# A change to a kernel

A Trainium2 kernel in Tile. Each change is traced through the code before it is run; then its result is given, and at the end why.

## The inputs

From the reference program:

~~~python
D_MODEL = 1024
BATCH = 1
SEQ = 256
DEPTH = 1
GRID_W = 64
CTX_LEN = 256
MLA_HEADS = 8
MLA_NOPE = 64
MLA_ROPE = 32
MLA_QK = MLA_NOPE + MLA_ROPE
MLA_V = 64
Q_LORA = 384
KV_LORA = 256
NA_HEADS = 8
NA_DIM = 64
NA_WIN_H = 8
NA_WIN_W = 16
MIX_WIDTH = MLA_HEADS * MLA_V + NA_HEADS * NA_DIM
Q_COLS = Q_LORA + NA_HEADS * NA_DIM
KV_COLS = KV_LORA + MLA_ROPE + 2 * NA_HEADS * NA_DIM
N_GROUPS = 4
EXPERTS_PER_GROUP = 4
N_EXPERTS = N_GROUPS * EXPERTS_PER_GROUP
TOP_K_IN_GROUP = 2
D_EXPERT = 512
Q_BLOCK = 128
ROPE_THETA = 10000.0
NORM_EPS = 1e-6
MASK_VALUE = -1e30
CHUNK = 64
D_MIX = D_MODEL
HEAD_DIM = 64
N_HEADS_A = 8
N_HEADS_B = 8
D_A = N_HEADS_A * HEAD_DIM
D_B = N_HEADS_B * HEAD_DIM
SG_BLOCK = 128
D_FF = 2816
CONV_W = 3
EPS = 1e-6
D_IN = 2 * D_A + 3 * D_B + N_HEADS_B
_drawn_inputs = setup_inputs
def setup_inputs(seed=0):
    out = dict(first_inputs(seed))
    for name, value in second_inputs(seed + 1).items():
        if name != "x":
            out[name + "_2"] = value
    return out
def setup_inputs(seed=0):
    import zlib
    import numpy as np
    out = dict(_drawn_inputs(seed))
    spreads = {}
    factors = {'b_mod': 2.728,
     'norm_attn_g': 8.0,
     'norm_ffn_g': 4.956,
     'q_a_norm_g': 8.0,
     'kv_a_norm_g': 8.0,
     'na_rel_bias': 4.467,
     'b_router_group': 8.0,
     'b_router_expert': 8.0,
     'norm_mix_g_2': 3.508,
     'sg_ln_g_2': 7.938,
     'norm_ffn_g_2': 11.191,
     'b_conv_2': 22.955,
     'norm_final_g_2': 21.554,
     'sg_b_2': 3.254}
    for name, (base, spread) in spreads.items():
        noise = np.random.default_rng([zlib.crc32(name.encode()), seed]).standard_normal(out[name].shape)
        drawn = base * np.exp(spread * noise) if base else spread * noise
        out[name] = __import__('jax').numpy.asarray(drawn.astype(out[name].dtype))
    for name, factor in factors.items():
        out[name] = (out[name] * factor).astype(out[name].dtype)
    return out
~~~

## The kernel

This version passes the check below. Parts that the changes do not touch are left out, as marked.

~~~python
import math
from contextlib import ExitStack
import numpy as np
import concourse.bass as bass
import concourse.tile as tile
from concourse import mybir
F32 = mybir.dt.float32
F32R = mybir.dt.float32r
I32 = mybir.dt.int32
AF = mybir.ActivationFunctionType
OP = mybir.AluOpType
AX = mybir.AxisListType
PSUM = bass.MemoryType.PSUM
P = 128
D = 1024
KD = 8
T = 256
# ... lines 18 to 20 left out
CAP = 64
# ... lines 22 to 24 left out
class Cols:
    def __init__(self):
        self.at, self.parts, self.n = {}, [], 0
    def add(self, name, a):
        a = np.asarray(a)
        if a.shape[0] < P:
            a = np.concatenate([a, np.zeros((P - a.shape[0],) + a.shape[1:], a.dtype)])
        a = a.reshape(P, -1)
        self.at[name] = (self.n, self.n + a.shape[1])
        self.parts.append(a)
        self.n += a.shape[1]
    def array(self):
        return np.ascontiguousarray(np.concatenate(self.parts, axis=1))
def _consts():
    c, ca, cz = Cols(), Cols(), Cols()
    f = np.float32
    c.add("ident", np.eye(P, dtype=f))
    t = np.arange(P)
    c.add("sel", (t[:, None] % 32 == np.arange(2)[None, :]).astype(f))
    c.add("before", (t[:, None] < t[None, :]).astype(f))
    s = np.arange(T)
    cz.add("upto0", (t[:, None] <= s[None, :]).astype(f))
    cz.add("upto1", (t[:, None] + P <= s[None, :]).astype(f))
    cz.add("causal", np.where(t[None, :] <= t[:, None], 0.0, NEG).astype(f))
    cz.add("pick", -(t[:, None] % 32 == np.arange(8)[None, :]).astype(f))
    q = np.arange(P) % 64
    k = np.arange(64)
    st = np.clip(q - 8, 0, 48)
    ok = (k[None, :] >= st[:, None]) & (k[None, :] < st[:, None] + 16)
    ca.add("win", np.where(ok, 0.0, NEG).astype(f))
    half = 16
    inv = (f(10000.0) ** (-np.arange(0, half, 2, dtype=f) / f(half))).astype(f)
    pos = np.arange(T)
    ang = np.concatenate([(pos // 64).astype(f)[:, None] * inv, (pos % 64).astype(f)[:, None] * inv], axis=1)
    cos, sin = np.cos(ang).astype(f), np.sin(ang).astype(f)
    ca.add("cos", cos.reshape(2, P, 16).transpose(1, 0, 2))
# ... lines 61 to 66 stand in the diff
    v = np.asarray(v).reshape(-1, P)
    return v.T
def _mmaj(w):
    k, m = w.shape[0] // P, w.shape[1] // P
    a = w.reshape(k, P, m, P).transpose(2, 1, 0, 3).reshape(m, P, k * P)
# ... lines 72 to 77 left out
def _pad(a):
    return np.concatenate([a, np.zeros((P, 2048 - a.shape[1]), a.dtype)], axis=1)[None]
# ... lines 80 to 91 left out
PRE_LAG = 2
DECAY_AT = ['', '', 't', 'c', '', 'd0', 'd4', '']
WARM_Z = 8
NORM_AT = (0, 2)
ATTEND = ['d2 s0 g1 g0 s1', 'd6 g2 g3', 's2', 's3', '', '', '', '']
# ... lines 97 to 103 stand in the diff
         "B6 C5 B7 A7 C6 C7")
MANUAL = {mybir.EngineType.PE}
WPB = 2
RAW = 4
BIG = 13
def layout(i):
    g = {k: np.asarray(v) for k, v in i.items()}
# ... lines 111 to 116 stand in the diff
    v.add("b_mod", _col(g["b_mod"][0]))
    for n in ("norm_attn_g", "q_a_norm_g", "norm_ffn_g", "kv_a_norm_g", "norm_mix_g_2", "norm_ffn_g_2"):
        v.add(n, _col(g[n][0]))
    v.add("final_norm_g", _col(g["final_norm_g"]))
# ... lines 121 to 124 left out
    br = np.concatenate([g["b_router_group"][0], g["b_router_expert"][0]])
    v.add("b_router", np.broadcast_to(br, (P, 20)))
# ... lines 127 to 129 left out
    out["vec"] = v.array()
    VEC_AT.update(v.at)
    out["xT"] = np.ascontiguousarray(g["x"][0].T.reshape(KD, P, T).transpose(1, 0, 2))
    out["cT"] = np.ascontiguousarray(g["ctx"][0].T.reshape(KD, P, T).transpose(1, 0, 2))
# ... lines 134 to 136 left out
    out["wmod"] = np.ascontiguousarray(np.concatenate([m1, m23], axis=0))
# ... lines 138 to 145 left out
        _pad(np.concatenate([q2, kr2], axis=1)),
# ... lines 147 to 155 left out
    out["wA"] = np.ascontiguousarray(np.concatenate(wa, axis=0))
    rb = np.pad(g["na_rel_bias"][0][:, 4:11].transpose(1, 0, 2), ((0, 0), (0, 0), (48, BW - 48 - 31)))
    out["relb"] = np.tile(rb.reshape(1, -1), (64, 1))
    we = np.empty((NE, 6, P, 2048), np.float32)
# ... lines 160 to 162 left out
    out["wE"] = we
# ... lines 164 to 174 left out
    ]
    out["wC"] = np.ascontiguousarray(np.concatenate(wc, axis=0))
    out["sgw"] = np.ascontiguousarray(g["sg_w_2"][0].transpose(2, 0, 1))
    out["sgb"] = np.ascontiguousarray(g["sg_b_2"][0])
# ... lines 179 to 185 stand in the diff
    mm = nc.tensor.matmul
    dbg = dbg or {}
    def dump(name, ap):
        if name in dbg:
            nc.sync.dma_start(dbg[name], ap)
    with ExitStack() as top:
        def pool(st, name, bufs=1, side="left", **kw):
            return st.enter_context(tc.tile_pool(name=name, bufs=bufs, side=side, reuse_waits="tile", **kw))
        cp = pool(top, "cp")
        pool(top, "gapW").tile([P, 16], F32, name="gapW")
        wp = pool(top, "wp", bufs=WPB)
        pool(top, "gapH").tile([P, 16], F32, name="gapH")
        ho = pool(top, "ho")
        rawp = pool(top, "rawp", bufs=RAW, side="right")
        psp = top.enter_context(tc.tile_pool(name="psp", bufs=8, space=PSUM))
        top.enter_context(tc.manual_schedule(engines=MANUAL))
        X = cp.tile([P, KD, T], F32, name="X")
        V = cp.tile([P, vec.shape[1]], F32, name="V")
        C = cp.tile([P, consts.shape[1]], F32, name="C")
        vcut, ccut = vat["norm_attn_g"][1], cat["sel"][1]
        nc.sync.dma_start(V[:, :vcut], vec[:, :vcut])
        nc.sync.dma_start(X, xT)
        nc.gpsimd.dma_start(C[:, :ccut], consts[:, :ccut])
# ... lines 209 to 211 left out
        def warm(func, after_):
            follow(nc.scalar.activation(junk, eps, func), after_)
# ... lines 214 to 220 left out
        def cst(name):
            a, b = cat[name]
            return C[:, a:b]
        ident = cst("ident")
# ... lines 225 to 233 left out
        after = [None]
        hold = []
        def follow(d, e):
            tc.add_manual_dep(d.ins, e.ins.name, order_only, reason="first things first")
# ... lines 238 to 242 left out
        def pieces(n, cuts):
            return [(n * i // cuts, n * (i + 1) // cuts) for i in range(cuts)]
        def load(src, n=2048, pl=None, cuts=1):
            t = (pl or rawp).tile([P, 2048], F32, name=nm_("raw"), tag="raw")
            for a, b in pieces(n, cuts):
                queue(nc.sync.dma_start(t[:, a:b], src[:, a:b]))
            return t
        splitpools = [wp]
        turn = [0]
        def split(src, n=2048, pl=None):
            return halves(load(src, n, pl), n)
        def halves(raw, n=2048, slots=None, step=1024, on=None):
            out = []
            for a in range(0, n, step):
                b = min(a + step, n)
                if slots is None:
                    pl = splitpools[turn[0] % len(splitpools)]
                    turn[0] += 1
                    hl = pl.tile([P, 2048], F32R, name=nm_("w"), tag="w")
                else:
                    hl = slots.tile([P, 2048], F32R, name=nm_("whl"), tag="raw")
                h, l = hl[:, :1024], hl[:, 1024:]
                hc = nc.scalar.copy(h[:, : b - a], raw[:, a:b])
                after[0] = (on or nc.vector).tensor_sub(l[:, : b - a], raw[:, a:b], h[:, : b - a])
                if hold:
# ... lines 268 to 270 left out
                    follow(hc, g[0])
                    follow(after[0], g[1])
                out.append((h, l))
            return out
        def pairhl(name):
            return (ho.tile([P, KD, T], F32R, name=name + "H", tag="tH"), ho.tile([P, KD, T], F32R, name=name + "L", tag="tL"))
# ... lines 277 to 281 left out
        def moe_chunk(i):
            p, r = divmod(i, 12)
            return wE[2 * p + r % 2, r // 2]
        def square_sum(acc_, m, src, pl, tag):
            if m == 0:
                nc.scalar.activation(acc_, src, AF.Square)
            else:
                sq = pl.tile([P, acc_.shape[-1]], F32, name=nm_("sq"), tag=tag)
                return nc.scalar.activation(sq, src, AF.Square), nc.vector.tensor_add(acc_, acc_, sq)
        def rstd_cols(sums, n, col):
# ... lines 292 to 295 left out
            return nc.scalar.activation(col, pc[:, :nb], AF.Sqrt, bias=eps, scale=1.0 / n), nc.vector.reciprocal(col, col)
        def spread(col):
            nb = col.shape[-1]
            pb = bank()
            for b in range(nb):
                mm(pb[:, b * P:(b + 1) * P], col[:, b:b + 1].to_broadcast([P, P]), ident, start=True, stop=True)
            return pb
        sr = ExitStack()
        with ExitStack() as sa:
            ap = pool(sa, "ap")
            big = pool(sr, "big", bufs=BIG, side="right")
            def bigt(shape, name, dt=F32):
                n = int(np.prod(shape[1:]))
                t = big.tile([P, 2048], dt, name=name, tag="raw")
                t = t[:shape[0], :n]
                if len(shape) == 3:
                    return t.rearrange("p (a b) -> p a b", a=shape[1])
                if len(shape) == 4:
                    return t.rearrange("p (a b c) -> p a b c", a=shape[1], b=shape[2])
                return t
# ... lines 316 to 349 left out
            with ExitStack() as sp:
# ... lines 351 to 376 left out
                col = pp.tile([P, 4], F32, name="colA")
# ... lines 378 to 397 left out
                def gemv(c):
                    raw = mraw[c] if c in mraw else load(wmod[c])
# ... lines 400 to 422 left out
                def ready_w(group):
                    c = {"A": 0, "B": 3, "C": 4}[group]
                    raw = wraw[c] if c in wraw else load(wA[c])
# ... lines 426 to 548 left out
            lexp = [None]
# ... lines 550 to 553 left out
                pt = ar.tile([P, 512], F32, name=nm_("P"), tag="P", bufs=LEAD + 1)
# ... lines 555 to 558 left out
            class Unit:
# ... lines 560 to 579 left out
                def turn(self):
                    pt = bank()
                    for kb in range(4):
                        nc.tensor.transpose(pt[:, kb * P:(kb + 1) * P], self.p[:, kb * P:(kb + 1) * P], ident)
                    self.pS = ar.tile([P, 512], F32, name=nm_("pS"), tag="pS", bufs=4)
                    nc.scalar.copy(self.pS, pt)
            def values(ua, ub):
                pair, b, na = ua.pair, ua.b, ua.na
                tb = slice(b * P, (b + 1) * P)
# ... lines 589 to 597 left out
            def attend(na, fills, every, extra):
# ... lines 599 to 604 left out
                for i, u in enumerate(us):
# ... lines 606 to 627 left out
            def ukv_v(b):
                ps = bank()
                tb = slice(b * P, (b + 1) * P)
# ... lines 631 to 635 left out
            def uq(g):
                ws_ = halves(load(wA[10 + g], 1152), 1152, step=768)
                for b in range(2):
                    pqs[b, g] = bank()
                    tb = slice(b * P, (b + 1) * P)
# ... lines 641 to 646 left out
            def uq_rope(b, g):
                cb = cs[:, b:b + 1].to_broadcast([P, 4, 16])
                sb_ = sn[:, b:b + 1].to_broadcast([P, 4, 16])
                qt = ar.tile([P, 4, 96], F32, name=nm_("qt"), tag="qt", bufs=2)
# ... lines 651 to 653 left out
                for lo, ca, cb_, op in ((64, cb, sb_, OP.subtract), (80, sb_, cb, OP.add)):
                    ta = ar.tile([P, 4, 16], F32, name=nm_("ta"), tag="ta", bufs=1)
                    tb_ = ar.tile([P, 4, 16], F32, name=nm_("tb"), tag="tb", bufs=1)
# ... lines 657 to 661 left out
            def uq_turn(b, g):
                pt = bank()
                for j in range(4):
                    nc.tensor.transpose(pt[:96, j * P:(j + 1) * P], qts[b, g][:, j], ident)
                gates.append(nc.scalar.activation(QM[:, 4 * g:4 * g + 4, b * P:(b + 1) * P], pt[:96].rearrange("p (j t) -> p j t", j=4), AF.Copy,
                                                  scale=96 ** -0.5))
            ukv = []
            def fill(what):
                for w in what.split():
# ... lines 671 to 677 left out
                    else:
                        if not ukv:
                            ukv.extend(split(wA[9]))
# ... lines 681 to 694 left out
            bigB = [None]
# ... lines 696 to 698 left out
            def moe_next():
                i = moe_q[0]
                moe_q[0] += 1
                n = i - len(KIND)
# ... lines 703 to 709 stand in the diff
                    tc.add_manual_dep(d.ins, (used[n] if n >= 0 else moe_gate[0]).ins.name, complete, reason="prefetch")
                return t
            w_raw = {c: load(wA[c]) for c in (12, 13)}
            w_raw.update({c: load(wA[c]) for c in (14, 15)})
            ws = {}
            def w_out_tile(c0, ks, m, then=None):
# ... lines 716 to 719 left out
                for i, k in enumerate(ks):
                    s = slice((m % 2) * 512 + i * P, (m % 2) * 512 + (i + 1) * P)
                    mm3(ps[:, :T], (h[:, s], l[:, s]), (oH[:, k], oL[:, k]), i == 0, i == 3)
                nc.vector.scalar_tensor_tensor(X[:, m], ps[:, :T], mod2[:, m:m + 1], X[:, m], op0=OP.mult, op1=OP.add)
# ... lines 724 to 734 left out
        sb = ExitStack()
        bp = pool(sb, "bp")
        br = pool(sb, "br", bufs=2)
        bigB.append(pool(sb, "bigB", bufs=3))
# ... lines 739 to 744 stand in the diff
        ws[14], ws[15] = halves(w_raw[14]), halves(w_raw[15], slots=bigB[-1])
        wr = vv("w_router").rearrange("p (k n) -> p k n", n=20)
        wrG = sgt[:, 0:160].rearrange("p (k n) -> p k n", n=20)
        nc.vector.tensor_mul(wrG, wr, G2.unsqueeze(2).to_broadcast([P, KD, 20]))
        wrS = sgt[:, 160:320].rearrange("p (k n) -> p k n", n=20)
        nc.vector.tensor_mul(wrS, wr, mod2[:, 8:16].unsqueeze(2).to_broadcast([P, KD, 20]))
# ... lines 751 to 753 left out
        tks = {}
        acc2 = mix[:, 0:T]
        sqs = [mix[:, T:2 * T], mix[:, 2 * T:3 * T]]
# ... lines 757 to 778 left out
        for g in range(2):
            for b in range(2):
                tks[g, b] = bank()
                for k in range(4):
                    nc.tensor.transpose(tks[g, b][:, k * P:(k + 1) * P], X[:, 4 * g + k, b * P:(b + 1) * P], ident)
        ready.extend(moe_next() for _ in range(len(KIND) - moe_q[0]))
        dump("x1", X)
        with sb:
            def small(shape, name, dt=F32):
                return bp.tile([P] + shape, dt, name=name)
            def bc(ap_, n):
                return ap_.unsqueeze(len(ap_.shape)).to_broadcast(list(ap_.shape) + [n])
            col = small([2], "colB")
            for b in range(2):
                sq_ = nc.scalar.activation(col[:, b:b + 1], lgs[b][:, 32:33], AF.Sqrt, bias=eps, scale=1.0 / D)
            warm(AF.Exp, sq_)
            nc.vector.reciprocal(col, col)
            L, ex = [sgt[:, o:o + 40].rearrange("p (b g j) -> p b g j", b=2, j=4) for o in (320, 360)]
            for b in range(2):
                nc.vector.scalar_tensor_tensor(L[:, b].rearrange("p g j -> p (g j)"), lgs[b][:, 0:20], col[:, b:b + 1], lg0, op0=OP.mult, op1=OP.add)
            gF = vv("final_norm_g")
            nc.vector.tensor_mul(gFM, gF, vv("norm_mix_g_2"))
            prio = cst("prio").rearrange("p (b g j) -> p b g j", b=2, j=4)
            mx_ = small([2, 5], "mx_")
# ... lines 803 to 812 stand in the diff
            oh = small([2, 5, 4], "oh")
            nc.vector.tensor_tensor(oh, e1, bc(mx_, 4), op=OP.is_equal)
            d2 = small([2, 5, 4], "d2")
            nc.vector.scalar_tensor_tensor(d2, oh, NEG, L, op0=OP.mult, op1=OP.add)
            mx2 = small([2, 5], "mx2")
            nc.vector.tensor_reduce(mx2, d2, axis=AX.X, op=OP.max)
            nc.vector.tensor_tensor(e1, d2, bc(mx2, 4), op=OP.is_equal)
            nc.vector.tensor_mul(e1, e1, prio)
            nc.vector.tensor_reduce(mx2, e1, axis=AX.X, op=OP.max)
            nc.vector.tensor_tensor(e1, e1, bc(mx2, 4), op=OP.is_equal)
# ... lines 823 to 825 left out
            sel = small([2, 4, 4], "sel")
            nc.vector.tensor_mul(sel, top, bc(goh, 4))
            self_ = sel.rearrange("p b g j -> p (b g j)")
            sel = sel.rearrange("p b g j -> p b (g j)")
            rk = bank()
            mm(rk[:, 0:32], cst("before"), self_, start=True, stop=False)
            mm(rk[:, 16:32], ones, sel[:, 0], start=False, stop=True)
            place = small([2, 16], "place")
            nc.vector.scalar_tensor_tensor(place, sel, -1000.0, rk[:, 0:32].rearrange("p (b n) -> p b n", b=2), op0=OP.mult, op1=OP.add)
# ... lines 835 to 847 stand in the diff
            nc.vector.tensor_reduce(den[:, :, 0:1], ex[:, :, 0:1], axis=AX.X, op=OP.add)
            nc.vector.reciprocal(den, den)
            cw = small([2, 4], "cw")
# ... lines 851 to 857 stand in the diff
                mm(rk2[:, 0:16], ones, sel[:, 1], start=False, stop=True)
                most = small([1], "most")
                nc.vector.tensor_reduce(most, rk2[:, 0:16], axis=AX.X, op=OP.max)
                nc.vector.tensor_copy(mosti, most)
                over = d2.rearrange("p b g j -> p (b g j)")[:, :32].rearrange("p (b n) -> p b n", b=2)
                nc.vector.scalar_tensor_tensor(over, place, float(CAP) - 1000.0, comb, op0=OP.is_ge, op1=OP.mult)
                ovT = sgt[:16, :T]
                ot = bank()
                for b in range(2):
                    nc.tensor.transpose(ot[:16, b * P:(b + 1) * P], over[:, b], ident)
                nc.vector.tensor_copy(ovT, ot[:16, :T])
                nc.gpsimd.dma_start(ovD, ovT)
                dump("comb", comb)
            mosti = small([1], "mosti", I32)
            ovD = tc.dram_tile([16, T], F32, name="ovD")
            pend = None
            def combine(yH, yL, ST, then=None):
                for m in range(KD):
# ... lines 876 to 878 left out
                    mm(o, yH[:, m * P:(m + 1) * P], ST, start=True, stop=False)
                    mm(o, yL[:, m * P:(m + 1) * P], ST, start=False, stop=True)
                    if m % 2 == 1:
                        for mi in (m - 1, m):
                            e = nc.vector.scalar_tensor_tensor(X[:, mi], ps[:, (mi % 2) * T:(mi % 2 + 1) * T], mod2[:, 24 + mi:25 + mi], X[:, mi],
                                                               op0=OP.mult, op1=OP.add)
# ... lines 885 to 893 left out
            YY = bigt([P, 2, D], "YY", F32R)
            yH, yL = YY[:, 0], YY[:, 1]
            def affine(dst, src, k, on_vector):
                if on_vector:
                    nc.vector.tensor_scalar(dst, src, G2[:, k:k + 1], mod2[:, 8 + k:9 + k], op0=OP.mult, op1=OP.add)
                else:
                    nc.scalar.activation(dst, src, AF.Identity, scale=G2[:, k:k + 1], bias=mod2[:, 8 + k:9 + k])
# ... lines 901 to 910 stand in the diff
            for p in range(8):
                def pairmm(ps, c0):
                    for hf in range(2):
                        wa, wb = next_pair()
                        for kk in range(4):
                            k = 4 * hf + kk
                            s = slice(kk * 512, (kk + 1) * 512)
                            la = mm(ps[0:64], XE[:, k, 0:64], wa[:, s], start=k == 0, stop=k == KD - 1)
                            lb = mm(ps[64:128], XE[:, k, 64:128], wb[:, s], start=k == 0, stop=k == KD - 1)
                        freed(la, lb)
                if p == 1:
                    late_routing()
                pg = bank()
# ... lines 924 to 937 stand in the diff
                pairmm(pu, 2)
                if 0 < p < 7:
                    combine(*pend)
                sg = sgt
                nc.scalar.activation(sg, pg, AF.Silu)
                hd = sgt.rearrange("p (f t) -> p f t", f=4)
                for hf in range(2):
                    o = slice(hf * 256, hf * 256 + 256)
                    nc.vector.scalar_tensor_tensor(sg[:, o], sg[:, o], wt, pu[:, o], op0=OP.mult, op1=OP.mult)
                for hf in range(2):
                    o = slice(hf * 256, hf * 256 + 256)
                    pt = bank()[:, :256]
                    for i in range(2):
                        nc.tensor.transpose(pt[:, i * P:(i + 1) * P], hd[:, 2 * hf + i], ident)
                    nc.scalar.copy(sg[:, o], pt)
                if p < 7:
                    slots_of(p + 1)
                    gather(p + 1)
                pd = [bank(), bank()]
                for hf in range(2):
                    wa, wb = next_pair()
                    for ff in range(2):
                        f = 2 * hf + ff
                        for n in range(2):
                            s = slice(ff * D + n * 512, ff * D + (n + 1) * 512)
# ... lines 963 to 965 left out
                for n in range(2):
                    o = slice(n * 512, (n + 1) * 512)
                    ylast = (nc.scalar.copy(yH[:, o], pd[n]), nc.vector.tensor_sub(yL[:, o], pd[n], yH[:, o]))
                pend = (yH, yL, ST)
                if p == 2:
                    n_most = nc.values_load(mosti[0:1, 0:1], min_val=0, max_val=T)
                if p == 6:
                    last[0] = None
# ... lines 974 to 983 stand in the diff
                        with tc.For_i(0, NE, 1) as e:
                            nc.gpsimd.dma_start(cr, ovD[bass.ds(e, 1)].to_broadcast([P, T]))
                            def dload(c):
                                t = fw[c % 2]
                                nc.sync.dma_start(t, wE[bass.ds(e, 1), c].rearrange("o p n -> p (o n)"))
                                return t
                            wg = [dload(0), dload(1)]
                            for f in range(4):
                                pg = bank()
                                for k in range(KD):
                                    s = slice((k % 4) * 512 + f * P, (k % 4) * 512 + (f + 1) * P)
# ... lines 995 to 997 left out
                            for f in range(4):
                                pu = bank()
                                for k in range(KD):
                                    s = slice((k % 4) * 512 + f * P, (k % 4) * 512 + (f + 1) * P)
# ... lines 1002 to 1005 left out
                            for m in range(KD):
                                ps = bank()
                                for f in range(4):
                                    s = slice((f % 2) * D + m * P, (f % 2) * D + (m + 1) * P)
                                    mm(ps[:, :T], wd[f // 2][:, s], hid[:, f], start=f == 0, stop=f == 3)
                                nc.vector.scalar_tensor_tensor(X[:, m], ps[:, :T], mod2[:, 24 + m:25 + m], X[:, m], op0=OP.mult, op1=OP.add)
            hH, hL = pairhl("z")
            pre = []
            raw0 = load(wC[0], cuts=2)
            hlast = list(ylast)
            def pre_high(i):
                hl = wp.tile([P, 2048], F32R, name=nm_("w"), tag="w")
                pre.append((hl[:, :1024], hl[:, 1024:]))
                return nc.scalar.copy(pre[i][0], raw0[:, i * 1024:(i + 1) * 1024])
            def pre_low(i, on):
                return on.tensor_sub(pre[i][1], raw0[:, i * 1024:(i + 1) * 1024], pre[i][0])
            def operands(k, e):
                if k in PRE_AT:
                    follow(pre_high(PRE_AT.index(k)), hlast[0])
                follow(e, hlast[1])
                hlast[0] = nc.scalar.activation(hH[:, k], X[:, k], AF.Copy, scale=gFM[:, k:k + 1])
# ... lines 1027 to 1031 left out
            for i, on in enumerate((nc.vector, nc.gpsimd)):
                low = pre_low(i, on)
                if i == 0:
                    follow(low, hlast[1])
                    hlast[1] = low
            for k in range(KD):
                if k in ON_POOL:
                    xg = sqs[ON_POOL.index(k) % 2]
                    nc.gpsimd.tensor_mul(xg, X[:, k], gFM[:, k:k + 1].to_broadcast([P, T]))
                    nc.gpsimd.tensor_sub(hL[:, k], xg, hH[:, k])
                else:
                    d = nc.vector.scalar_tensor_tensor(hL[:, k], X[:, k], gFM[:, k:k + 1], hH[:, k], op0=OP.mult, op1=OP.subtract)
                    follow(d, hlast[1])
# ... lines 1045 to 1049 left out
        with ExitStack() as sc:
            rawC = pool(sc, "rawC", bufs=2, side="right")
            wpC = pool(sc, "wpC", bufs=2, side="right")
            splitpools[:] = [wpC, wpC, wp, wp]
# ... lines 1054 to 1056 left out
            cr = pool(mst, "cr1", bufs=2)
            seq = [rawp, rawp, rawC, rawp, rawp, rawC]
            wq = [0]
            def csplit(i):
# ... lines 1061 to 1063 left out
                return split(wC[i], pl=seq[wq[0] % 6])
            def proj2_pair(wa, wb, lag):
                ps = [bank(), bank()]
                for _, i, k in sorted([(k, 0, k) for k in range(KD)] + [(k + lag, 1, k) for k in range(KD)]):
                    h, l = (wa, wb)[i]
                    s = slice(k * P, (k + 1) * P)
# ... lines 1070 to 1077 left out
            def proj2(hl):
                ps = bank()
                h, l = hl
                for k in range(KD):
                    s = slice(k * P, (k + 1) * P)
                    mm3(ps[:, :T], (h[:, s], l[:, s]), (hH[:, k], hL[:, k]), k == 0, k == KD - 1)
                return ps
            def tokproj(c0, meanwhile={}):
                pw = [bank(), bank()]
                for c in range(2):
                    ch = csplit(c0 + c)
                    for kk in range(4):
                        k = 4 * c + kk
                        h, l = ch[kk // 2]
                        s = slice((kk % 2) * 512, (kk % 2 + 1) * 512)
                        for b in range(2):
                            tb = slice(b * P, (b + 1) * P)
# ... lines 1095 to 1099 left out
            nc.gpsimd.dma_start(lnr, sgln[0:1].to_broadcast([P, 512]))
            sbr = mx.tile([P, 4, P], F32, name="sbr")
            sbv = sgb.rearrange("(j two) t -> two j t", two=2)
            for r in range(2):
                nc.gpsimd.dma_start(sbr[64 * r:64 * r + 64], sbv[r:r + 1].to_broadcast([64, 4, P]))
            sw = mx.tile([P, 8, P], F32, name="sw")
            nc.gpsimd.dma_start(sw, sgw)
            nc.gpsimd.memset(sw[64:128, :, 0:64], 0.0)
            CZ = mx.tile([P, constsZ.shape[1]], F32, name="CZ")
            nc.gpsimd.dma_start(CZ, constsZ)
# ... lines 1110 to 1120 left out
            def squares(k):
                sq = acc2 if k == 0 else dec.rearrange("p a b -> p (a b)")[:, (k % 6) * 512:(k % 6 + 1) * 512].rearrange("p (a b) -> p a b", a=2)
                nc.scalar.activation(sq[:, 0], X[:, k], AF.Square)
                nc.scalar.activation(sq[:, 1], X[:, k], AF.Square, scale=gF[:, k:k + 1])
# ... lines 1125 to 1133 left out
            for k in range(KD):
                s = slice(k * 8, (k + 1) * 8)
# ... lines 1136 to 1140 left out
            def norms():
# ... lines 1142 to 1145 left out
                nc.vector.tensor_scalar(r1c, pc[:, 0:2], 1.0 / D, EPS, op0=OP.mult, op1=OP.add)
# ... lines 1147 to 1208 left out
            def gate_tok(pw):
                for b in range(2):
                    nc.scalar.activation(va[:, b * 8:(b + 1) * 8].rearrange("p g d -> p (g d)"), pw[b], AF.Gelu,
                                         scale=rzc[:, b:b + 1])
                st = mx.tile([P, 16], F32, name="st")
# ... lines 1214 to 1301 left out
            for b in range(2):
                nc.scalar.activation(vb[:, b], pw[b], AF.Copy, scale=rzc[:, b:b + 1])
            wt = csplit(10) + csplit(11)
            pss = [bank() for _ in range(4)]
            def w_out_part(i, part):
                h, l = wt[i]
                for k in range(4 * part, 4 * part + 4):
                    s = slice(k * P, (k + 1) * P)
# ... lines 1310 to 1315 left out
            for k in range(KD):
                nc.vector.scalar_tensor_tensor(X[:, k], X[:, k], gF[:, k:k + 1], r1, op0=OP.mult, op1=OP.mult)
# ... lines 1318 to 1321 left out
            for c in range(0, 4, 2):
                if c:
                    wt = csplit(10 + c) + csplit(11 + c)
                    pss = [bank() for _ in range(4)]
                for i in range(4):
# ... lines 1327 to 1331 left out
                    flast = (nc.scalar.activation(fH[:, m], X[:, m], AF.Copy, scale=gN[:, m:m + 1]),
                             nc.vector.scalar_tensor_tensor(fL[:, m], X[:, m], gN[:, m:m + 1], fH[:, m], op0=OP.mult, op1=OP.subtract))
# ... lines 1334 to 1339 left out
            for k in range(KD):
                for b in range(2):
                    mm(yo[b][k // 4][:, (k % 4) * P:(k % 4 + 1) * P], X[:, k, b * P:(b + 1) * P], ident, start=k % 4 == 0, stop=False)
# ... lines 1343 to 1345 left out
            sq_ = nc.scalar.activation(colD, pc[:, 0:2], AF.Sqrt, bias=eps, scale=1.0 / D)
# ... lines 1347 to 1350 left out
            cr = pool(sc, "cr2", bufs=2)
            pool(sc, "gapD").tile([P, 16], F32, name="gapD")
            wpD = pool(sc, "wpD", bufs=4)
            hH, hL = fH, fL
            rD = cc.tile([P, T], F32, name="rD")
            gfr = cc.tile([P, D], F32, name="gfr")
            nc.gpsimd.dma_start(gfr, gfin[0:1].to_broadcast([P, D]))
            wcv = vv("w_conv").rearrange("p (j n) -> p j n", j=3)
            bcv = vv("b_conv")
            def ff_up(i):
# ... lines 1361 to 1366 left out
                for v, ps in enumerate(pss):
                    n = i + NF * v
                    a = cr.tile([P, T], F32, name=f"a{i}{v}", tag="a", bufs=6)
                    t = cr.tile([P, T], F32, name=f"t{i}{v}", tag="t", bufs=4)
                    nc.vector.tensor_mul(t, ps[:, :T], rD)
                    nc.scalar.activation(a, t, AF.Identity, bias=bcv[:, n:n + 1], scale=wcv[:, 2, n:n + 1])
                    nc.vector.scalar_tensor_tensor(a[:, 1:], t[:, 0:T - 1], wcv[:, 1, n:n + 1], a[:, 1:], op0=OP.mult, op1=OP.add)
                    nc.vector.scalar_tensor_tensor(a[:, 2:], t[:, 0:T - 2], wcv[:, 0, n:n + 1], a[:, 2:], op0=OP.mult, op1=OP.add)
# ... lines 1375 to 1379 left out
                mH = cr.tile([P, T], F32R, name=f"mH{i}", tag="mH", bufs=3)
                mL = cr.tile([P, T], F32R, name=f"mL{i}", tag="mL", bufs=3)
# ... lines 1382 to 1384 left out
            def ff_down(i, m):
# ... lines 1386 to 1388 left out
                for b in range(2):
                    tb = slice(b * P, (b + 1) * P)
                    for n in range(2):
                        s = slice(n * 512, (n + 1) * 512)
# ... lines 1393 to 1406 left out
            for b in range(2):
                s2 = cr.tile([P, 2], F32, name=f"s2{b}", tag="s2")
                sm = cr.tile([P, 1], F32, name=f"sm{b}", tag="sm")
                yt = cr.tile([P, D], F32, name=f"yt{b}", tag="yt")
                for n in range(2):
                    o = slice(n * 512, (n + 1) * 512)
                    sq = cr.tile([P, 512], F32, name=f"fsq{b}{n}", tag="fsq")
                    d = nc.scalar.activation(sq, yo[b][n], AF.Square, accum_out=s2[:, n:n + 1])
                    if b:
                        follow(d, root)
                    scaled = nc.vector.tensor_mul(yt[:, o], yo[b][n], gfr[:, o])
                follow(scaled, nc.vector.tensor_add(sm, s2[:, 0:1], s2[:, 1:2]))
                root = nc.scalar.activation(sm, sm, AF.Sqrt, bias=eps, scale=1.0 / D)
                nc.vector.reciprocal(sm, sm)
                nc.vector.tensor_scalar(yt[:, 0:512], yt[:, 0:512], sm, None, op0=OP.mult)
                nc.sync.dma_start(out[b * P:(b + 1) * P, 0:512], yt[:, 0:512])
# ... lines 1423 to 1429 stand in the diff
    arrays = layout(inputs)
    nc = _bacc.Bacc("TRN2", target_bir_lowering=False, num_devices=1)
    args, feed = {}, {}
    for name in _INS:
        feed[f"in_{name}"] = arrays[name]
        args[name] = nc.dram_tensor(f"in_{name}", arrays[name].shape, F32, kind="ExternalInput").ap()
    args["out"] = nc.dram_tensor("out_0", (T, D), F32, kind="ExternalOutput").ap()
    with tile.TileContext(nc, **TCARGS) as tc:
        build(tc, **args)
    r = _run(nc, [feed], core_ids=[0])
    return r.results[0]["out_0"].reshape(1, T, D)
~~~

## The check

Each version is built for the chip and then run in the instruction-level simulator with its race detector on. The run must end, and the outputs must be finite and agree with the reference within bounds. A version can fail by a data race, a semaphore race, a deadlock, NaN or inf, wrong values, a read of memory that it has not written, or a refusal by the build. The simulator fills memory that was never written with NaN and refuses most reads of bytes that still belong to an earlier tile. Tile gives a tile its slot at its first write; tiles of one tag take their slots in the order in which the code first writes them, while other ready work may be reordered; a deadlock over slots is found when the kernel is built. The race detector takes semaphore waits and drains, with what follows from them, as order. Queue order serves between TensorE's matmuls and transposes, except in the row-tile case below; on another engine it does not order a compute instruction's write after an earlier compute instruction's read, whatever the distance. It also counts as data races, when nothing orders them, two engines on one PSUM bank and 32-partition quadrant, reads included; two matmuls from different row tiles of one tiling mode into one bank and quadrant; and two Pool instructions in which different Q7 cores both read or both write the same 16 partitions, the cores being counted from each operand's start partition. A wait on an engine's compute instruction covers its earlier compute instructions. Most reads of SBUF or PSUM bytes last written under another tensor's name are refused, padding included.

## Change 1, to the kernel above

~~~diff
--- before.py
+++ after.py
@@ -61,6 +61,7 @@
     ca.add("sin", sin.reshape(2, P, 16).transpose(1, 0, 2))
     ca.add("ropeT", np.concatenate([cos.T, cos.T, -sin.T, sin.T], axis=0))
     c.add("slot", np.broadcast_to(np.arange(CAP, dtype=f) - f(1000.0), (P, CAP)))
+    c.add("tok", 1.0 + t[:, None] + P * np.arange(2, dtype=f)[None, :])
     c.add("prio", np.broadcast_to(np.array([4, 3, 2, 1], f), (P, 10, 4)))
     return c, ca, cz
 def _col(v):
@@ -97,7 +98,7 @@
 LAG = 2
 DELAY_FROM = NF - 2
 LASTCUT = 94
-KIND = [1] * 9 + [0, 0, 1, 0, 0, 2, 2, 2, 3, 3, 4, 1]
+KIND = [1] * 9 + [0, 0, 1, 0, 0, 2, 2, 2, 3, 3, 1]
 FIRST = "m0 w0 m1 w3"
 WARM = 5
 EARLY = ("pA g0 r0 s0 c0 h0 g1 c1 h1 A0 g2 A1 c2 h2 pB g3 B0 B1 c3 h3 A2 B2 pC g4 C0 C1 B3 c4 g5 h4 A3 C2 A4 c5 h5 B4 C3 g6 A5 c6 g7 h6 B5 C4 l0 A6 c7 h7 "
@@ -111,6 +112,7 @@
     out = {}
     for n, c in zip(("consts", "constsA", "constsZ"), _consts()):
         out[n] = c.array()
+    out["tokr"] = np.ascontiguousarray(np.broadcast_to(1.0 + np.arange(T, dtype=np.float32), (P, T)))
     v = Cols()
     cc = np.stack([g["c"][0], g["c_ctx"]], axis=-1)
     v.add("cond", cc.reshape(KD, P, 2).transpose(1, 0, 2))
@@ -179,7 +181,7 @@
     out["sgln"] = np.ascontiguousarray(g["sg_ln_g_2"][0].reshape(1, 512))
     out["gfin"] = np.ascontiguousarray(g["norm_final_g_2"].reshape(1, D))
     return out
-def build(tc, xT, cT, consts, constsA, constsZ, vec, wmod, wA, relb, wE, wC, sgw, sgb, sgln, gfin, out, dbg=None):
+def build(tc, xT, cT, consts, constsA, constsZ, tokr, vec, wmod, wA, relb, wE, wC, sgw, sgb, sgln, gfin, out, dbg=None):
     nc = tc.nc
     vat = VEC_AT
     cat, catA, catZ = [c.at for c in _consts()]
@@ -703,7 +705,7 @@
                 kind = KIND[i % len(KIND)]
                 if kind == 0:
                     return load(moe_chunk(i), cuts=2 if i >= LASTCUT else 1)
-                pl, tag = {1: (big, "raw"), 2: (bigB[-1], "raw"), 3: (wp, "w"), 4: (ho, "tL")}[kind]
+                pl, tag = {1: (big, "raw"), 2: (bigB[-1], "raw"), 3: (wp, "w")}[kind]
                 t = pl.tile([P, 2048], F32, name=nm_("raw"), tag=tag)
                 for a, b in pieces(2048, 2 if i >= LASTCUT else 1):
                     d = queue(nc.sync.dma_start(t[:, a:b], moe_chunk(i)[:, a:b]))
@@ -739,6 +741,8 @@
         mix = bigt([P, 2048], "mix")
         XE = mix[:, :KD * P].rearrange("p (k s) -> p k s", k=KD)
         sgt = mix[:, 1024:1536]
+        tokrow = mix[:, 1792:2048]
+        nc.gpsimd.dma_start(tokrow, tokr)
         warm(AF.Sqrt, lexp[0])
         G2 = bp.tile([P, KD], F32, name="G2")
         nc.vector.scalar_tensor_tensor(G2, mod2[:, 16:24], 1.0, vv("norm_ffn_g"), op0=OP.add, op1=OP.mult)
@@ -803,10 +807,11 @@
             nc.vector.tensor_reduce(mx_, L, axis=AX.X, op=OP.max)
             nc.vector.tensor_sub(L, L, bc(mx_, 4))
             lexp[0] = nc.scalar.activation(ex, L, AF.Exp)
-            hT = ho.tile([P, 2, D], F32, name="hT", tag="tH")
+            hTH = ho.tile([P, 2, D], F32R, name="hTH", tag="tH")
+            hTL = ho.tile([P, 2, D], F32R, name="hTL", tag="tL")
             for g in range(2):
                 for b in range(2):
-                    follow(nc.scalar.activation(hT[:, b, g * 512:(g + 1) * 512], tks[g, b], AF.Copy, scale=col[:, b:b + 1]), lexp[0])
+                    follow(nc.scalar.activation(hTH[:, b, g * 512:(g + 1) * 512], tks[g, b], AF.Copy, scale=col[:, b:b + 1]), lexp[0])
             e1 = small([2, 5, 4], "e1")
             nc.vector.scalar_tensor_tensor(e1, L, 0.0, prio, op0=OP.is_ge, op1=OP.mult)
             nc.vector.tensor_reduce(mx_, e1, axis=AX.X, op=OP.max)
@@ -835,13 +840,22 @@
             slot = cst("slot")
             SS = {}
             def slots_of(p):
-                SS[p] = mix[:, 1536 + p % 2 * 256:1792 + p % 2 * 256].rearrange("p (b e s) -> p b e s", b=2, e=2)
+                st = mix[:, 1536:1792]
+                SS[p] = st.rearrange("p (b s) -> p b s", b=2), st.bitcast(F32R).rearrange("p (b s) -> p b s", b=2)
                 for b in range(2):
-                    nc.vector.tensor_tensor(SS[p][:, b], bc(place[:, b, 2 * p:2 * p + 2], CAP),
-                                            slot.unsqueeze(1).to_broadcast([P, 2, CAP]), op=OP.is_equal)
-                SS[p] = SS[p].rearrange("p b e s -> p b (e s)")
-            slots_of(0)
-            comb = small([2, 4, 4], "comb")
+                    d = nc.vector.tensor_tensor(SS[p][1][:, b].rearrange("p (e s) -> p e s", e=2), bc(place[:, b, 2 * p:2 * p + 2], CAP),
+                                                slot.unsqueeze(1).to_broadcast([P, 2, CAP]), op=OP.is_equal)
+                return d
+            placed = slots_of(0)
+            for g in range(2):
+                for b in range(2):
+                    o = slice(g * 512, (g + 1) * 512)
+                    placed_ = nc.vector.scalar_tensor_tensor(hTL[:, b, o], tks[g, b], col[:, b:b + 1], hTH[:, b, o], op0=OP.mult, op1=OP.subtract)
+                    pass
+                    placed = placed_
+            cb = small([2, 17], "cb")
+            nc.gpsimd.tensor_copy(cb[:, :, 16:17], cst("tok").unsqueeze(2))
+            comb = cb[:, :, 0:16].rearrange("p b (g j) -> p b g j", j=4)
             nc.vector.tensor_mul(comb, exe, top)
             den = small([2, 5], "den")
             nc.vector.tensor_reduce(den[:, :, 1:5], comb, axis=AX.X, op=OP.add)
@@ -851,7 +865,7 @@
             nc.vector.tensor_mul(cw, den[:, :, 1:5], goh)
             nc.vector.tensor_mul(cw, cw, den[:, :, 0:1].to_broadcast([P, 2, 4]))
             nc.vector.tensor_mul(comb, comb, bc(cw, 4))
-            comb = comb.rearrange("p b g j -> p b (g j)")
+            comb = cb[:, :, 0:16]
             def late_routing():
                 rk2 = bank()
                 mm(rk2[:, 0:16], ones, sel[:, 0], start=True, stop=False)
@@ -901,10 +915,11 @@
             def gather(p):
                 for g in range(2):
                     ps = bank()
-                    for k in range(4):
-                        for b in range(2):
-                            d = (4 * g + k) * P
-                            mm(ps[:, k * P:(k + 1) * P], hT[:, b, d:d + P], SS[p][:, b], start=b == 0, stop=b == 1)
+                    for i, ht in enumerate((hTH, hTL)):
+                        for k in range(4):
+                            for b in range(2):
+                                d = (4 * g + k) * P
+                                mm(ps[:, k * P:(k + 1) * P], ht[:, b, d:d + P], SS[p][1][:, b], start=i + k + b == 0, stop=i + k + b == 5)
                     for k in range(4):
                         affine(XE[:, 4 * g + k], ps[:, k * P:(k + 1) * P], 4 * g + k, k % 2)
             gather(0)
@@ -924,14 +939,14 @@
                 pairmm(pg, 0)
                 aux = bank()
                 for b in range(2):
-                    nc.tensor.transpose(aux[:, b * P:(b + 1) * P], SS[p][:, b], ident)
-                for b in range(2):
-                    mm(aux[:, 256:272], SS[p][:, b], comb[:, b], start=b == 0, stop=b == 1)
+                    mm(aux[:, 0:17], SS[p][0][:, b], cb[:, b], start=b == 0, stop=b == 1)
+                wt = br.tile([P, 2], F32, name=f"wt{p}", tag="wt")
+                nc.vector.tensor_copy(wt[0:64, 0:1], aux[0:64, 2 * p:2 * p + 1])
+                nc.vector.tensor_copy(wt[64:128, 0:1], aux[64:128, 2 * p + 1:2 * p + 2])
+                nc.vector.tensor_copy(wt[:, 1:2], aux[:, 16:17])
                 ST = br.tile([P, T], F32R, name=f"ST{p}", tag="ST")
-                nc.vector.tensor_copy(ST, aux[:, :T])
-                wt = br.tile([P, 1], F32, name=f"wt{p}", tag="wt")
-                nc.vector.tensor_copy(wt[0:64], aux[0:64, 256 + 2 * p:257 + 2 * p])
-                nc.vector.tensor_copy(wt[64:128], aux[64:128, 257 + 2 * p:258 + 2 * p])
+                nc.vector.tensor_scalar(ST, tokrow, wt[:, 1:2], None, op0=OP.is_equal)
+                wt = wt[:, 0:1]
                 pu = bank()
                 if p == 7:
                     combine(*pend)
@@ -974,10 +989,12 @@
                     with tc.If(n_most > CAP):
                         spare = [bigB[-1].tile([P, 2048], F32, name=f"spare{c}", tag="raw") for c in range(3)]
                         H2f, fw = spare[0].rearrange("p (k t) -> p k t", k=KD), spare[1:]
+                        hR = fw[0].rearrange("p (b d) -> p b d", b=2)
+                        nc.vector.tensor_add(hR, hTH, hTL)
                         for k in range(KD):
                             ps = bank()
                             for b in range(2):
-                                nc.tensor.transpose(ps[:, b * P:(b + 1) * P], hT[:, b, k * P:(k + 1) * P], ident)
+                                nc.tensor.transpose(ps[:, b * P:(b + 1) * P], hR[:, b, k * P:(k + 1) * P], ident)
                             affine(H2f[:, k], ps[:, :T], k, False)
                         hc = bigt([P, 5, T], "hc")
                         hid, cr = hc[:, 0:4], hc[:, 4]
@@ -1423,7 +1440,7 @@
                 nc.scalar.activation(yt[:, 512:], yt[:, 512:], AF.Copy, scale=sm)
                 nc.sync.dma_start(out[b * P:(b + 1) * P, 512:], yt[:, 512:])
 TCARGS = dict(schedule_with_timeline_sim=True)
-_INS = ["xT", "cT", "consts", "constsA", "constsZ", "vec", "wmod", "wA", "relb", "wE", "wC", "sgw", "sgb", "sgln", "gfin"]
+_INS = ["xT", "cT", "consts", "constsA", "constsZ", "tokr", "vec", "wmod", "wA", "relb", "wE", "wC", "sgw", "sgb", "sgln", "gfin"]
 def kernel(**inputs):
     import concourse.bacc as _bacc
     from concourse.bass_utils import run_bass_kernel_spmd as _run
~~~

### Trace

1. The diff, hunk by hunk.
 - `_consts` gains "tok", two columns of C.
 - `KIND` loses its 4, and the kind table loses `(ho, "tL")`.
 - A new input `tokr` [128,256] is added to `layout`, `build` and `_INS`.
 - `tokrow = mix[:, 1792:2048]` is filled by a Pool DMA.
 - `hT` (F32, tag tH) becomes `hTH` and `hTL` (F32R, tags tH and tL).
 - `slots_of` goes from two alternating 256-column areas of `mix` to one, written through an F32R bitcast. `hTL` is filled from `tks`, and `comb` moves into `cb` [P,2,17].
 - `gather` accumulates both halves in one bank.
 - `aux` becomes 17 columns, and `ST` comes from an `is_equal` against `tokrow`.
 - The overflow block adds `hR` in `fw[0]`.

2. "tok": `t` is int64, so `1.0 + t[:, None]` is float64, and adding the float32 row keeps float64. `array()` concatenates without a cast, so `consts` becomes float64 while its DRAM tensor is F32. The values 1..256 are exact in either type. Whether the runner converts is not on the printed lines, so this stays a side risk. `tokr` is float32.

3. `mix` layout: XE takes 0..1023, `sgt` 1024..1535, the slot area 1536..1791 and `tokrow` 1792..2047. `acc2` and `sqs` lie in 0..767. The old second slot area is the one that `tokrow` takes, and `slots_of` no longer names it. `tokrow` is wholly written by a [128,256] DMA before ST reads it, and Tile tracks that dependence. No overlap on the printed lines.

4. Is the single slot area overwritten too early? In trip p, `aux` reads `SS[p][0]` before `slots_of(p + 1)` writes. `gather(p)` read it a trip earlier. Tile orders the write after those reads, and `combine` uses ST instead. The F32 and F32R views belong to one tensor. Closed.

5. `gather`: `start` needs i+k+b = 0, so only the first matmul. `stop` needs 5, so only i=1, k=3, b=1. The Trainium skill's PSUM page says that `first_mm` clears the bits of the whole bank and that later matmuls overwrite where a bit is clear. Hence (i=0, k=1, b=0) overwrites columns 128..255, its b=1 adds, and both i=1 matmuls add. For k=3 the order is overwrite, add, add, add. All operands are F32R. The sums are right.

6. `hTL` reads one PSUM input, `tks[g, b]`, plus SBUF `hTH`, which is legal for VectorE. ACT's read of that bank comes first, and `hTH` is a real dependence between them. Its tL slot follows `oL`, and the chunk that used tL is gone. The later z pair must wait for `hTL`'s readers, which are earlier in the code.

7. `aux`: column 16 of `cb` is written by Pool from C, and columns 0..15 by VectorE, so all 17 are written. A one-hot row yields token+1, and an empty slot yields 0, which no entry of `tokrow` equals. `wt[:, 1:2]` is written on all 128 partitions before ST uses it. `wt[:, 0:1]` keeps the old weight. ST has slot e*64+s on partitions and the token on columns, as the transpose gave. Correct.

8. `hR`: `fw[0]` is `spare[1]`, 2048 columns viewed as [P,2,1024], matching `hTH`. The transposes read it before `dload(0)` rewrites it. Its values are sound, provided that the spare tiles can be allotted.

9. Ring length. The old list has 9+12 = 21 entries, the new one 9+11 = 20. The new kinds by index: 0..8 are 1; 9 and 10 are 0; 11 is 1; 12 and 13 are 0; 14..16 are 2; 17 and 18 are 3; 19 is 1. That makes eleven of kind 1, four of kind 0 (RAW=4), three of kind 2 (`bigB` bufs=3) and two of kind 3 (WPB=2). Big holds 11 + `mix` + `YY` = 13 = BIG. Each class fits its pool in the steady state. The question is who holds `bigB` when the overflow block asks for it.

10. Each trip consumes six pairs, 12 chunks: two pairs in each `pairmm` and two in the down projection. Trip 0 uses 0..11, trip 3 uses 36..47, trip 6 uses 72..83 and trip 7 uses 84..95. The `tc.If(n_most > CAP)` sits under `if p == 6:`, directly after `last[0] = None`, so it precedes trip 7 in the code. It makes three `spare` tiles in `bigB[-1]`, tag "raw", all live together: `H2f` and both of `fw`. That is every slot of the pool.

11. Old ring at that point: the chunks still to be used are 84..95, and 84 mod 21 = 0, so the indices are 0..11. Those are kinds 1 and 0 only: ten big and two raw. No `bigB` slot was held, and big had 10+2 = 12 of 13 in use, leaving one for `hc`. The old length fits the block exactly.

12. New ring: 84 mod 20 = 4, so the indices are 4..15. Chunk 94 is index 14 and chunk 95 is index 15, both kind 2. They take two of the three `bigB` slots, and their readers are the last down-projection matmuls of trip 7.

13. Are 94 and 95 requested before the block? `moe_next` makes chunk i depend on `used[i - 20]`, that is chunks 74 and 75, consumed in trip 6's first `pairmm`. The body of `freed` and `next_pair` is left out. The ring keeps `len(KIND)` chunks prefetched, and a refill on freeing places both loads in trip 6, ahead of the block.

14. Then the spares can get only one slot (chunk 76's, freed in trip 6). The other two wait for chunks 94 and 95 to be released by trip 7's matmuls. PE is in `MANUAL`, so its order is as written: the block's transposes and matmuls come first. The language makes the If a discrete unit, so with PE's order as written trip 7's matmuls cannot move ahead. The spare's first write waits for a release that stands behind it. The count is compile-time, so it matters even if no expert overflows.

15. Weighing. The arithmetic of gather, ST and weights holds, and the float64 constant is an unresolved side risk. The slot cycle of steps 12 to 14 is met at build time on every schedule, provided that refill follows freeing. The forecast is a deadlock over `bigB` slots.

Verdict before the run: it deadlocks (chance of passing: 13 in 100).

### Result

The version deadlocked.

~~~text
DeadlockException: Deadlock detected!
Tile raw603_4020 (needed by I-4021, InstDMACopy from kernel.py::250) is waiting for a slot of tag 'raw' of pool 'rawp' (bufs=4); all of that tag's slots are held by raw548_3549, raw549_3559, raw552_3576, raw553_3578.
Tile spare1_3727 (needed by I-3725, BassTileConditionalBlock from kernel.py::989) is waiting for a slot of tag 'raw' of pool 'bigB' (bufs=3); only 2 of that tag's slots are held (by raw554_3588, raw555_3591), but this control-flow block can't start until as many are free as its body uses.
If the tiles on a line above must be live at the same time, raise bufs= for their tag or give some of them another tag.
  line 1454, in kernel: with tile.TileContext(nc, **TCARGS) as tc:
~~~

## Trying a fix

Steps 12 to 14 found it. `bigB` (bufs=3) is held by raw554_3588 and raw555_3591, most likely chunks 94 and 95, while spare1_3727's block needs three free slots. The repair is a `KIND` order with no kind 2 at indices 4 to 15.

~~~diff
--- before.py
+++ after.py
@@ -99,5 +99,5 @@
 DELAY_FROM = NF - 2
 LASTCUT = 94
-KIND = [1] * 9 + [0, 0, 1, 0, 0, 2, 2, 2, 3, 3, 1]
+KIND = [1] * 9 + [0, 0, 1, 0, 0, 3, 3, 2, 2, 2, 1]
 FIRST = "m0 w0 m1 w3"
 WARM = 5
~~~

Chunks 84 to 95 now take six big, four raw and two `wp` slots; the three `bigB` chunks, 76 to 78, are consumed in trip 6. Big then has 8 of 13 slots held, so `hc` fits. Length and class counts stay. New risk: `pre_high` must wait for chunks 94 and 95 in `wp`, but their readers stand earlier, as should those of `ws[14]` in the first round. The float64 `tok` column stays a side risk. A pass is likely. Chance of passing: 79 in 100.

The patched version was refused by the build.

~~~text
DOES NOT COMPILE: [INTERNAL_ERROR] [NCC_INLA001] Unhandled exception with message: === BIR verification failed ===
Reason: Instruction output is consumed by FP32r matmult I-2496 but is not rounded to FP32r
Instruction: I-2223
Opcode: DMACopy
Instruction Source: (DMACopy: I-2223)Source Kernel "kernel:"File "kernel.py",line 745
Output index: 0
Argument AP:
Access Pattern: [[2048,128],[1,256]]
Offset: 1792
Memory Location: {mix_2222}@SB<0,98272>(128x8192)#Internal DebugInfo: <mix_2222||[128, 2048]>
[cut]
~~~

### A second try, on top of the first

The deadlock is gone and a refusal that it hid now shows. Consumer I-2496 is an FP32r matmul; writer I-2223 is the DMA of line 745 that fills `tokrow`, offset 1792 of mix_2222, with unrounded F32. Only `gather` reads `mix` as F32R, through `st.bitcast(F32R)` at columns 1536 to 1791. The ranges are disjoint, so the verifier evidently judges the whole memory location, in which `sgt` and XE are F32 too. The bitcast line of the change set this off. The one-hots need an F32R tile of their own, 1024 bytes per partition. The left side is likely tight, so `small` takes its F32 tiles from the vacated columns of `mix`. The float64 "tok" of step 2 is cast too.

~~~diff
--- before.py
+++ after.py
@@ -62,5 +62,5 @@
     ca.add("ropeT", np.concatenate([cos.T, cos.T, -sin.T, sin.T], axis=0))
     c.add("slot", np.broadcast_to(np.arange(CAP, dtype=f) - f(1000.0), (P, CAP)))
-    c.add("tok", 1.0 + t[:, None] + P * np.arange(2, dtype=f)[None, :])
+    c.add("tok", (1.0 + t[:, None] + P * np.arange(2, dtype=f)[None, :]).astype(f))
     c.add("prio", np.broadcast_to(np.array([4, 3, 2, 1], f), (P, 10, 4)))
     return c, ca, cz
@@ -789,6 +789,16 @@
         dump("x1", X)
         with sb:
+            cut = [1536]
             def small(shape, name, dt=F32):
-                return bp.tile([P] + shape, dt, name=name)
+                a, b = cut[0], cut[0] + int(np.prod(shape))
+                if dt != F32 or b > 1792:
+                    return bp.tile([P] + shape, dt, name=name)
+                cut[0] = b
+                v = mix[:, a:b]
+                if len(shape) == 2:
+                    return v.rearrange("p (a b) -> p a b", a=shape[0])
+                if len(shape) == 3:
+                    return v.rearrange("p (a b c) -> p a b c", a=shape[0], b=shape[1])
+                return v
             def bc(ap_, n):
                 return ap_.unsqueeze(len(ap_.shape)).to_broadcast(list(ap_.shape) + [n])
@@ -840,7 +850,8 @@
             slot = cst("slot")
             SS = {}
+            onehot = bp.tile([P, 4 * CAP], F32R, name="onehot")
             def slots_of(p):
-                st = mix[:, 1536:1792]
-                SS[p] = st.rearrange("p (b s) -> p b s", b=2), st.bitcast(F32R).rearrange("p (b s) -> p b s", b=2)
+                st = onehot[:, 0:4 * CAP]
+                SS[p] = st.bitcast(F32).rearrange("p (b s) -> p b s", b=2), st.rearrange("p (b s) -> p b s", b=2)
                 for b in range(2):
                     d = nc.vector.tensor_tensor(SS[p][1][:, b].rearrange("p (e s) -> p e s", e=2), bc(place[:, b, 2 * p:2 * p + 2], CAP),
~~~

Every writer of `onehot` is the rounding `is_equal`, and no FP32r matmul reads `mix` any longer. The printed small tiles need 259 columns, so about 250 move into `mix`, which frees roughly the 1024 bytes that `onehot` takes in `bp`. Risks are an allocation that is short by a few bytes, left-out code that uses columns 1536 to 1791 of `mix`, another rounding refusal behind this one, and wrong values not yet seen. A pass is somewhat more likely than not. Chance of passing: 69 in 100.

The patched version passed the check.

The run confirms that both refusals are gone and that the values hold, not on a chip. The patch cures both faults. The `wp` tiles of `pre_high` now take the slots of chunks 94 and 95, which the old ring had outside `wp`. On the printed lines `pre_high` already came after their readers: it follows the copy in `ylast`, which needs the last down-projection matmuls. That the left side is tight was a guess at left-out lines, so the move of the `small` tiles into `mix` is not shown to be needed, nor is the cast of "tok".

## Why change 1 failed

A conditional block can start only when its pools can supply every slot that its body uses, taken or not. This rule comes from the first message. With 21 entries the chunks still due at the block had indices 0 to 11, none of kind 2, which left `bigB` free for the three spares.

The second fault has its own rule. An instruction such as this DMA from a kernel input, when it writes the memory location an FP32r matmul reads, has to round its output to FP32r. The verifier appears to judge the tile as a whole: the refused write and the one-hot columns do not overlap, and the build passed once the one-hots had a tile of their own while the DMA still filled `tokrow` in `mix`. Before the change, no printed FP32r matmul read `mix`: `gather` took `hT` and `SS[p]` as F32, and the split halves and `YY` are F32R tiles throughout.

On a chip. The build stops while the instructions are being ordered, so no program exists and nothing reaches a chip.

The trace in hindsight. The forecast of a deadlock was right. Steps 9 to 14 decided it: the ring lengths 21 and 20, the indices 4 to 15 and the two held `bigB` slots agree with the first message.

Step 14 is loose in one detail: "The spare's first write waits for a release". By the message the whole conditional block waits until three slots are free.

Step 13 rested on the left-out `freed` and `next_pair` for the refill, and the message bears it out by showing two held slots. Step 6's "Its tL slot follows `oL`" rested on left-out lines too.

Step 4 settled the question it asked, the order of the accesses to the slot area. Neither it nor step 5, which notes that the operands of `gather` are F32R, asked who else writes the tile `mix`, so the trace missed the second fault.

Neither message bears on the float64 doubt of step 2. Neither failing version reached the simulator, and the patched version casts the column.

To carry over. When the length or kinds of a prefetch ring change, recompute which chunks, and so which pool slots, are still held at a control-flow block, and compare the free slots with all that its body uses, whether or not the branch is taken. When an FP32r matmul comes to read part of a shared F32 tile, check every writer of that tile, or give the operand an F32R tile of its own.
